# A change to a kernel

A Trainium2 kernel in raw Bass. Each change is traced through the code before it is run; then its result is given, and at the end why.

## The inputs

From the reference program:

~~~python
D_MODEL = 1024
BATCH = 1
SEQ = 512
DEPTH = 2
QBLK = 128
NORM_EPS = 1e-6
ROPE_BASE = 10000.0
MAX_POS_OFFSET = 4096
A_HEADS = 8
A_HEAD_DIM = 64
IDX_HEADS = 4
IDX_DIM = 64
DSA_TOPK = 256
A_WIDTH = A_HEADS * A_HEAD_DIM
B_HEADS = 4
B_QK_DIM = 64
B_V_DIM = 128
RET_CHUNK = 128
B_WIDTH = B_HEADS * B_V_DIM
C_HEADS = 4
C_QK_DIM = 64
C_V_DIM = 128
C_WIDTH = C_HEADS * C_V_DIM
D_HEADS = 8
D_NOPE_DIM = 64
D_ROPE_DIM = 32
D_V_DIM = 64
D_Q_LORA = 256
D_KV_LORA = 128
D_WIDTH = D_HEADS * D_V_DIM
EVEN_MIX_WIDTH = A_WIDTH + B_WIDTH
ODD_MIX_WIDTH = C_WIDTH + D_WIDTH
EVEN_WIDTHS = (A_WIDTH, A_WIDTH, A_WIDTH, A_WIDTH,
               IDX_HEADS * IDX_DIM, IDX_DIM, IDX_HEADS,
               B_HEADS * B_QK_DIM, B_HEADS * B_QK_DIM,
               B_WIDTH, B_WIDTH)
ODD_WIDTHS = (C_HEADS * 2 * C_QK_DIM, C_HEADS * 2 * C_QK_DIM,
              C_WIDTH, C_WIDTH,
              D_Q_LORA, D_KV_LORA, D_ROPE_DIM, D_WIDTH)
EVEN_IN = sum(EVEN_WIDTHS)
DEPTH_2 = 1
def setup_inputs(seed=0):
    out = dict(first_inputs(seed))
    for name, value in second_inputs(seed + 1).items():
        if name != "x":
            out[name + "_2"] = value
    return out
def setup_inputs(seed=0):
    import zlib
    import numpy as np
    out = dict(_drawn_inputs(seed))
    spreads = {}
    factors = {'diff_subln': 24.474,
     'mla_q_norm': 8.0,
     'mla_kv_norm': 8.0,
     'ffn1_norm_2': 4.303,
     'mix_norm_2': 2.78,
     'hgrn_lb_logits_2': 5.255,
     'hgrn_out_norm_2': 6.952,
     'gdn_out_norm_2': 5.898,
     'ffn2_norm_2': 4.919}
    for name, (base, spread) in spreads.items():
        noise = np.random.default_rng([zlib.crc32(name.encode()), seed]).standard_normal(out[name].shape)
        drawn = base * np.exp(spread * noise) if base else spread * noise
        out[name] = __import__('jax').numpy.asarray(drawn.astype(out[name].dtype))
    for name, factor in factors.items():
        out[name] = (out[name] * factor).astype(out[name].dtype)
    return out
~~~

## The kernel

This version passes the check below. Parts that the changes do not touch are left out, as marked.

~~~python
from contextlib import ExitStack
import numpy as np
import concourse.bass as bass
from concourse import mybir
F32 = mybir.dt.float32
I32 = mybir.dt.int32
ALU = mybir.AluOpType
ACT = mybir.ActivationFunctionType
AX = mybir.AxisListType
P = 128
T = 512
NT = T // P
# ... lines 13 to 26 left out
B_H, B_K, B_V = 4, 64, 128
EV = dict(aq=0, ak=512, av=1024, ag=1536, iq=2048, ik=2304, iw=2368, bq=2372, bk=2628, bv=2884, bg=3396)
C_H, C_K, C_V = 4, 64, 128
M_H, M_N, M_R, M_V = 8, 64, 32, 64
M_QL, M_KL = 256, 128
M_Q = M_N + M_R
# ... lines 33 to 47 left out
def constants():
# ... lines 49 to 64 left out
    gam = 1.0 - 2.0 ** (-5.0 - np.arange(B_H))
# ... lines 66 to 147 left out
class Program:
    def __init__(self, nc, ctx, A, out, stages):
# ... lines 150 to 161 left out
        self.row = sb("norm_row", [P, D])
# ... lines 163 to 168 left out
        sem = lambda name: ctx.enter_context(nc.semaphore(name))
        self.sem = sem
# ... lines 171 to 199 left out
        self.steps = {"dve": sem("dve_step"), "act": sem("act_step"), }
        self.step_n = {"dve": 0, "act": 0}
# ... lines 202 to 232 left out
        self.probs_ready = sem("probs_ready")
        self.queries_rotated = sem("queries_rotated")
# ... lines 235 to 240 stand in the diff
        self.softplus_exp = sem("softplus_exp")
        self.softplus_in = sem("softplus_in")
# ... lines 243 to 248 left out
        self.cum_scaled = sem("cum_scaled")
        self.decays_beta = sem("decays_beta")
        self.decays_used = sem("decays_used")
        self.products_ready = sem("products_ready")
# ... lines 253 to 286 left out
    def const(self, name, n=None):
        a, b = self.const_at[name]
        return self.consts[:, a:b]
# ... lines 290 to 303 left out
        bank = among[at % len(among)]
# ... lines 305 to 307 left out
    def bank(self, key):
        return self.psum[:, self.jobs[key][0], :]
    def turn(self, key):
        return self.jobs[key][1]
    def full_of(self, key):
        return self.bank_full[self.jobs[key][0]]
    def free_of(self, key):
        return self.bank_free[self.jobs[key][0]]
    def one_more(self, who):
        self.step_n[who] += 1
        return self.steps[who]
# ... lines 319 to 327 left out
def pe_transpose(K, pe, key, src, n_cols=P):
    bank = K.next_bank(key)
# ... lines 330 to 334 left out
def pe_token_major(K, pe, key, act, n_cols, k0=0, nk=KD, col=0, blk=None, started=False, tiles=range(NT)):
    slot = K.ring[:, blk % SLOTS]
    for t in tiles:
        bank = K.next_bank((key, t))
# ... lines 339 to 346 left out
def pe_feature_major(K, pe, key, act, cols, blk, started=False):
    slot = K.ring[:, blk % SLOTS]
    for n, c in enumerate(cols):
        bank = K.next_bank((key, n))
# ... lines 351 to 357 left out
def pe_square(K, pe, key, act, after=None):
# ... lines 359 to 362 left out
def pe_square_half(K, pe, key, act, blk, half, k0, nk, after=None):
    slot = K.ring[:, blk % SLOTS]
    for t in range(NT):
        bank = pe_fresh(K, pe, (key, half, t))
# ... lines 367 to 374 left out
    K.banks_in_turn = LOW_BANKS
# ... lines 376 to 379 left out
        bank = pe_fresh(K, pe, (key, 0, t))
# ... lines 381 to 384 left out
    K.banks_in_turn = HIGH_BANKS
# ... lines 386 to 393 left out
    K.banks_in_turn = ALL_BANKS
# ... lines 395 to 399 left out
def pair(ap):
    return ap.rearrange("p (q t) -> p q t", q=2)
def quarters(K, blk, nk, inner=None):
# ... lines 403 to 420 left out
def pe_seven(K, pe, key, blk, nk, act, weights, tokens, token_major, inner=None, late_sums=False):
# ... lines 422 to 431 left out
        bank = pe_fresh(K, pe, (key, name))
# ... lines 433 to 447 left out
def dve_weight_sums(K, dve, blk, nk, weights, used, inner=None):
# ... lines 449 to 459 left out
def dve_token_sums(K, dve, act, nk, tokens, but_last=False, used=None):
# ... lines 461 to 477 left out
def dve_product(K, dve, key, name, out, other, op=ALU.add, scale=None, keep=False):
    key = (key, name)
    bank = K.bank(key)
    if len(out.shape) == 3:
        bank = pair(bank)
    dve.wait_ge(K.full_of(key), K.turn(key))
    if scale is None:
        ins = dve.tensor_tensor(out, other, bank, op)
    else:
        ins = dve.scalar_tensor_tensor(out, bank, scale, other, ALU.mult, ALU.add)
# ... lines 488 to 496 left out
def dve_seven_added(K, dve, key, quarter, copied, base, scale, between=None, finish=None):
# ... lines 498 to 520 left out
def dve_seven_fresh(K, dve, key, quarter, base, between=None):
# ... lines 522 to 532 left out
def mean_square(K, t, half=None):
# ... lines 534 to 537 left out
    elif s in ("ffn1", "ffn2"):
# ... lines 539 to 542 left out
def pe_next_norm(K, pe, s, same_banks=False):
    rows = scaled_rows(K, s)
    def turn(t):
        K.norm_n["pe"] += 1
        pe.wait_ge(K.rows_scaled, K.norm_n["pe"])
        for half in range(2):
            key = (s, "next", t, half)
            bank = K.next_bank(key, (K.jobs[((s, "out"), half, t)][0],) if same_banks else None)
            if K.turn(key) > 1:
                pe.wait_ge(K.free_of(key), K.turn(key) - 1)
            for c in range(4):
                kt = 4 * half + c
                last = pe.transpose(bank[:, c * P:(c + 1) * P], rows[:, t, kt * P:(kt + 1) * P], K.const("ident"))
            last.then_inc(K.full_of(key), 1)
    def after(t):
# ... lines 558 to 571 left out
def act_deviation(K, act, at, t, shifted):
    act.wait_ge(K.means_shifted, shifted)
    act.activation(K.stat[:, at + 12 + t:at + 13 + t], K.stat[:, at + 2 * t + 1:at + 2 * t + 2], ACT.Sqrt,
                   bias=K.stat[:, at + 8 + t:at + 9 + t]).then_inc(K.deviations, 1)
# ... lines 576 to 579 left out
        ins = act.activation(K.h_t[:, c, t * P:(t + 1) * P], K.bank(key)[:, c * P:(c + 1) * P], ACT.Copy,
                             scale=K.gains[:, gain + c:gain + c + 1])
# ... lines 582 to 669 left out
def pe_setup(K, pe, s):
# ... lines 671 to 673 left out
    bank = K.next_bank("gains")
    n = GAIN_COUNT
    pe.transpose(bank[:, 0:n], stage[0:n, 0, :], K.const("ident")[0:n, 0:n]).then_inc(K.full_of("gains"), 1)
    after = pe_next_norm(K, pe, "setup")
# ... lines 678 to 681 left out
def act_setup(K, act, s):
# ... lines 683 to 689 left out
    for t in range(NT):
# ... lines 691 to 694 left out
        act.activation(K.stat[:, 140 + t:141 + t], mean_square(K, t, 1), ACT.Sqrt,
                       bias=K.eps[:, 0:1]).then_inc(K.deviations, 1)
# ... lines 697 to 759 left out
        ins = dve.tensor_scalar(red[:, n, :], red[:, n, :], -3.1415925, None, ALU.max)
# ... lines 761 to 781 left out
    V = {}
# ... lines 783 to 794 left out
    V = ffn_views(K)
# ... lines 796 to 814 left out
    V = ffn_views(K)
# ... lines 816 to 825 left out
    before = ((s, FFN_BLOCKS - 1), "p2")
# ... lines 827 to 831 left out
        before = ((s, "out", n), "p2")
# ... lines 833 to 870 left out
    V = ffn_views(K)
# ... lines 872 to 931 left out
def over(ap, n, axis=1):
    shape = list(ap.shape)
    shape.insert(axis, n)
    return ap.unsqueeze(axis).to_broadcast(shape)
def attention_buffers(K, at):
    masked, at = K.carve(at, 2, T)
# ... lines 938 to 940 left out
def pe_attention(K, pe, tag, steps, bufs, beside=None, together=1):
# ... lines 942 to 974 left out
def act_attention(K, act, tag, steps, bufs, beside=None, ahead=None):
    masked, probs, probs_t = bufs
    n_steps, base = len(steps), K.att_base[tag]
    for n in range(n_steps + 1):
        if ahead:
            ahead(n)
        if n < n_steps:
# ... lines 982 to 985 left out
            act.activation(probs[:, n % 2, 0:nk], masked[:, n % 2, 0:nk], ACT.Exp,
                                  bias=K.stat[:, 20 + n % 4:21 + n % 4], scale=steps[n]["scale"],
# ... lines 988 to 998 left out
def dve_attention(K, dve, tag, steps, bufs, beside=None, together=1):
    masked, _, _ = bufs
# ... lines 1001 to 1004 left out
        bank = K.bank((tag, "s", n))
# ... lines 1006 to 1018 left out
        bank = K.bank((tag, "o", i))
# ... lines 1020 to 1092 left out
    V, e = {}, 0
# ... lines 1094 to 1096 left out
        V[name], e = K.carve(e, *shape)
# ... lines 1098 to 1103 left out
        V[name], e = K.carve(e, *shape)
# ... lines 1105 to 1116 left out
def even_steps(K, V):
    steps = []
    for ct in range(A_H // 2):
        for i, par in ((i, par) for i in range(NT) for par in range(2)):
            h, p, nk = 2 * ct + par, 64 * par, (i + 1) * P
            steps.append(dict(q=V["aq_t"][p:p + 64, ct, i * P:nk], k=V["ak_t"][p:p + 64, ct, 0:nk],
                              v=lambda kb, h=h: V["av"][:, kb, h * 64:(h + 1) * 64],
                              bias=V["select"][:, i - 1, 0:nk] if i else K.const("causal")[:, T - nk:T],
# ... lines 1125 to 1133 left out
        bank = K.next_bank(key, HIGH_BANKS)
# ... lines 1135 to 1139 left out
    V = even_views(K)
    K.banks_in_turn = LOW_BANKS
# ... lines 1142 to 1144 left out
    bank = pe_fresh(K, pe, (s, "ik"))
# ... lines 1146 to 1152 left out
    bank = pe_fresh(K, pe, (s, "ik2"))
    pe.matmul(bank[64:128, :], K.const("ident")[0:64, 0:64], V["ik_t"][0:64, 0, :], start=True,
              stop=True).then_inc(K.full_of((s, "ik2")), 1)
    bank = pe_fresh(K, pe, (s, "iw"))
# ... lines 1157 to 1178 left out
    K.banks_in_turn = LOW_BANKS
# ... lines 1180 to 1184 left out
        K.banks_in_turn = SIDE_BANKS
# ... lines 1186 to 1204 left out
        K.banks_in_turn = LOW_BANKS
    pe_attention(K, pe, "a", even_steps(K, V), V["att"], beside, 2)
    K.banks_in_turn = ALL_BANKS
# ... lines 1208 to 1218 left out
    bank = pe_fresh(K, pe, (s, "u", t))
# ... lines 1220 to 1251 left out
    V = even_views(K)
# ... lines 1253 to 1317 left out
        act.activation(even_quarter(V, EVEN_STREAMS[b], 1, 0), pair(K.bank(key)), ACT.Copy, scale=-1.0).then_inc(K.free_of(key), 1)
# ... lines 1319 to 1371 left out
    V = even_views(K)
# ... lines 1373 to 1446 left out
        ins = dve.tensor_tensor(m, m, V["bg"][:, t, :], ALU.mult)
# ... lines 1448 to 1458 left out
    ins = dve.tensor_tensor(V["kz"][:, t, :].rearrange("p (h c) -> p h c", h=B_H),
                            k.rearrange("p (h c) -> p h c", h=B_H), over(K.const("zeta"), 64, 2), ALU.mult)
# ... lines 1461 to 1463 left out
    bank = K.bank((s, "u", t))
# ... lines 1465 to 1500 left out
    V, e = {}, 0
# ... lines 1502 to 1505 left out
        V[name], e = K.carve(e, *shape)
# ... lines 1507 to 1511 left out
        V[name], e = K.carve(e, *shape)
# ... lines 1513 to 1524 left out
def diff_steps(K, V):
    steps = []
    for h in range(C_H):
        for i in range(NT):
            for half, out in ((0, "o1"), (1, "o2")):
                p, nk = 64 * half, (i + 1) * P
                steps.append(dict(q=V["cq_t"][p:p + 64, h, i * P:nk], k=V["ck_t"][p:p + 64, h, 0:nk],
                                  v=lambda kb, h=h: V["cv"][:, kb, h * P:(h + 1) * P],
                                  bias=K.const("causal")[:, T - nk:T], scale=C_K ** -0.5,
                                  out=V[out][:, i, h * P:(h + 1) * P]))
    return steps
def mla_steps(K, V):
    steps = []
    for h in range(M_H):
        for i in range(NT):
            nk = (i + 1) * P
            steps.append(dict(q=V["q_t"][0:M_Q, h % 4, i * P:nk], k=V["k_t"][0:M_Q, h % 4, 0:nk],
                              v=lambda kb, h=h: V["v"][:, kb, h * M_V:(h + 1) * M_V],
                              bias=K.const("causal")[:, T - nk:T], scale=M_Q ** -0.5,
# ... lines 1544 to 1553 left out
    V = odd_views(K)
# ... lines 1555 to 1574 left out
    K.banks_in_turn = LOW_BANKS
# ... lines 1576 to 1595 left out
        K.banks_in_turn = SIDE_BANKS
# ... lines 1597 to 1607 left out
        K.banks_in_turn = LOW_BANKS
# ... lines 1609 to 1643 left out
def act_odd(K, act, s):
    V = odd_views(K)
    for t in range(NT):
        key = ((s, "lat"), t)
        act.wait_ge(K.full_of(key), K.turn(key))
        act.copy(V["lat"][:, t, :], K.bank(key)[:, 0:M_QL + M_KL + M_R]).then_inc(K.free_of(key), 1)
# ... lines 1650 to 1654 left out
    act.activation(K.stat[:, 48:52], K.stat[:, 40:44], ACT.Sqrt, bias=K.eps[:, 0:1], scale=1.0 / M_QL).then_inc(K.one_more("act"), 1)
    act.activation(K.stat[:, 52:56], K.stat[:, 44:48], ACT.Sqrt, bias=K.eps[:, 0:1], scale=1.0 / M_KL).then_inc(K.latent_squares, 1)
    for name in ODD_BLOCKS:
        key = ((s, name), "p1")
        act.wait_ge(K.full_of(key), K.turn(key))
        act.copy(odd_quarter(V, name)(0, 0), pair(K.bank(key))).then_inc(K.free_of(key), 1)
        if name == "cq":
            for c in range(3):
# ... lines 1663 to 1665 left out
                act.activation(V["lat_t"][:, c, :], K.bank(key), ACT.Copy, scale=K.gains[:, gain:gain + 1]).then_inc(K.free_of(key), 1)
# ... lines 1667 to 1673 left out
    def beside_mla(n):
        h = (n + 5) // 4
        if 2 <= h < M_H and n % 4 == 3:
            act.wait_ge(K.full_of((s, "q_t", h)), K.turn((s, "q_t", h)))
            act.copy(V["q_t"][0:M_Q, h % 4, :], K.bank((s, "q_t", h))[0:M_Q, :]).then_inc(K.free_of((s, "q_t", h)), 1)
        h = (n + 4) // 4
        if 2 <= h < M_H and n % 4 == 0:
            act.wait_ge(K.full_of((s, "k_t", h)), K.turn((s, "k_t", h)))
            act.copy(V["k_t"][0:M_Q, h % 4, :], K.bank((s, "k_t", h))[0:M_Q, :]).then_inc(K.free_of((s, "k_t", h)), 1)
# ... lines 1683 to 1707 left out
def act_odd_stream(K, act, s, V, tile):
# ... lines 1709 to 1711 left out
    act.copy(V[name][:, t, :], K.bank(key)).then_inc(K.free_of(key), 1)
# ... lines 1713 to 1716 left out
def act_latents_up(K, act, s, V):
    for t in range(NT):
        for n, (c0, c1) in enumerate(((0, 512), (512, 768))):
            key = (s, "uq", t, n)
            act.wait_ge(K.full_of(key), K.turn(key))
            act.copy(V["qd"][:, t, c0:c1], K.bank(key)[:, 0:c1 - c0]).then_inc(K.free_of(key), 1)
    for t in range(NT):
        for n in range(2):
# ... lines 1725 to 1729 left out
            act.copy(full, bank[:, :, 0:M_N]).then_inc(K.one_more("act"), 1)
            act.copy(values, bank[:, :, M_N:M_N + M_V]).then_inc(K.free_of(key), 1)
def dve_odd(K, dve, s):
    V = odd_views(K)
# ... lines 1734 to 1751 left out
    def beside_diff(n):
# ... lines 1753 to 1760 left out
        if n in range(8, 12):
# ... lines 1762 to 1767 left out
            dve.tensor_copy(full[:, :, M_N:M_Q], rope.to_broadcast([P, M_H, M_R])).then_inc(
# ... lines 1769 to 1814 left out
    V = {}
# ... lines 1816 to 1844 left out
    V["y_h"], e = K.carve(e, NT, D)
    return V
# ... lines 1847 to 1854 stand in the diff
    for name, shape in (("state_s", (4, P)), ("decayed", (4, P)), ("resid", (4, P)), ("v_new", (4, P)),
                        ("q_state", (4, P)), ("kte", (2 * 4, P))):
        V[name], e = K.carve(e, *shape)
# ... lines 1858 to 1860 left out
        V[name], e = K.carve(e, n)
# ... lines 1862 to 1870 left out
def pe_mix(K, pe, s):
    V = mix_views(K)
    pe.wait_ge(K.taps_landed, 16)
    bank = pe_fresh(K, pe, (s, "taps"))
    pe.transpose(bank[:, 0:P], K.conv_w[:], K.const("ident")).then_inc(K.full_of((s, "taps")), 1)
# ... lines 1876 to 1881 left out
    for g in range(2):
        blk = K.next_block()
        pe.wait_ge(K.weight_landed[blk % SLOTS], K.landed_at[blk])
        pe_token_major(K, pe, (s, "hi", g), K.h_t, 512, blk=blk, tiles=HGRN_FIRST[g])
        rest = HGRN_REST[g]
        for lv in range(LEVELS):
# ... lines 1888 to 1896 left out
            if lv < len(rest):
# ... lines 1898 to 1901 left out
                pe_token_major(K, pe, (s, name, g), K.h_t, 512, blk=blk, tiles=[t])
# ... lines 1903 to 1937 left out
    K.banks_in_turn = LOW_BANKS
# ... lines 1939 to 1964 left out
    bank = pe_fresh(K, pe, (s, "gab"))
# ... lines 1966 to 1970 left out
def pe_delta_inputs_turned(K, pe, s, V):
    pe.wait_ge(K.free_of((s, "gab")), K.turn((s, "gab")))
    bank = pe_fresh(K, pe, (s, "gab_t"))
    raw = V["gd_raw"].rearrange("p t c -> p (t c)")
    pe.transpose(bank[:, 0:P], raw, K.const("ident")).then_inc(K.full_of((s, "gab_t")), 1)
def pe_hgrn_scores(K, pe, key, left, right, rows, ahead):
    bank = pe_fresh(K, pe, key)
# ... lines 1978 to 1984 left out
    K.banks_in_turn = WORK_BANKS
    pe.wait_ge(K.hgrn_k_to_end, g + 1)
    for h in range(4):
        bank = pe_fresh(K, pe, (s, "ke", g, h))
# ... lines 1989 to 2006 left out
        bank = pe_fresh(K, pe, (s, "hd", g, j))
# ... lines 2008 to 2013 left out
        bank = pe_fresh(K, pe, (s, "ho", g, j))
# ... lines 2015 to 2020 left out
    K.banks_in_turn = ALL_BANKS
# ... lines 2022 to 2026 left out
        bank = K.next_bank((key, n), FILL_BANKS)
# ... lines 2028 to 2041 left out
        bank = K.next_bank((key, t), FILL_BANKS)
# ... lines 2043 to 2065 left out
        bank = K.next_bank((key, name), FILL_BANKS)
# ... lines 2067 to 2084 left out
def pe_fresh(K, pe, key):
    bank = K.next_bank(key)
    if K.turn(key) > 1:
        pe.wait_ge(K.free_of(key), K.turn(key) - 1)
    return bank
def pe_gdn(K, pe, s, V):
    K.banks_in_turn = SIDE_BANKS
    pe.wait_ge(K.gdn_decays, 1)
    bank = pe_fresh(K, pe, (s, "gam"))
# ... lines 2094 to 2100 stand in the diff
        pe_gdn_prepare(K, pe, s, V, g, fill)
        pe_gdn_inverse_and_state(K, pe, s, V, g, fill)
# ... lines 2103 to 2106 left out
    K.banks_in_turn = ALL_BANKS
# ... lines 2108 to 2120 left out
def pe_gdn_prepare(K, pe, s, V, g, fill):
    c_qk = V["c_qk"][:, 4 * (g % 2):4 * (g % 2) + 4, :]
    for n in range(4):
        pe.wait_ge(K.squared, 4 * g + n + 1)
        bank = pe_fresh(K, pe, (s, "sums", g, n))
        pe.matmul(bank, K.const("ones"), gdn_squares(V, n), start=True, stop=True).then_inc(K.full_of((s, "sums", g, n)), 1)
    pe_take(fill, 6 if g else 8)
# ... lines 2128 to 2134 stand in the diff
            ts = slice(j * P, (j + 1) * P)
            for m in range(2):
# ... lines 2137 to 2146 left out
def gdn_squares(V, n):
    return V["sq" if n < 2 else "c_v"][:, n % 2, :]
# ... lines 2149 to 2159 stand in the diff
    pe.wait_ge(K.blocks_solved, 2 * g + 1)
    banks = [pe_fresh(K, pe, (s, "x5", g, p)) for p in range(2)]
# ... lines 2162 to 2172 left out
    turned = pe_fresh(K, pe, (s, "t5", g))
    banks = [pe_fresh(K, pe, (s, "r5", g, p)) for p in range(2)]
    for u in units:
        ins = pe.matmul(turned[b, 32 * u:32 * u + 32], V["block_t"][b, u, :], x5[b, u, :], start=True, stop=True)
# ... lines 2177 to 2186 left out
    def x6(bank, u):
        return pe.matmul(bank[64:128, 64 * (u % 8):64 * (u % 8) + 64], lower[0:64, u, 64:128], tt[0:64, u, :],
                         start=True, stop=True)
    def r6(bank, u):
        return pe.matmul(bank[0:64, 64 * (u % 8):64 * (u % 8) + 64], V["x6"][64:128, u, :], rr[64:128, u, 64:128],
                         start=True, stop=True)
    bank = pe_fresh(K, pe, (s, "x6", g, 0))
# ... lines 2194 to 2201 left out
    below, above = pe_fresh(K, pe, (s, "x6", g, 1)), pe_fresh(K, pe, (s, "r6", g, 0))
    for u in units[0:8]:
        last = x6(below, u + 8), r6(above, u)
    last[0].then_inc(K.full_of((s, "x6", g, 1)), 1)
    last[1].then_inc(K.full_of((s, "r6", g, 0)), 1)
# ... lines 2207 to 2209 left out
    bank = pe_fresh(K, pe, (s, "r6", g, 1))
    for u in units[8:16]:
        last = r6(bank, u)
    last.then_inc(K.full_of((s, "r6", g, 1)), 1)
    pe_take(fill, 2)
    pe.wait_ge(K.blocks_placed, 6 * g + 6)
    for p in range(2):
        pe.wait_ge(K.free_of((s, "r5", g, p)), K.turn((s, "r5", g, p)))
        pe.wait_ge(K.free_of((s, "r6", g, p)), K.turn((s, "r6", g, p)))
# ... lines 2219 to 2221 left out
    for j in range(NT):
# ... lines 2223 to 2237 left out
        bank = pe_fresh(K, pe, (s, "vn", g, j))
# ... lines 2239 to 2256 left out
        pe.wait_ge(K.products_ready, g + 1)
        bank = pe_fresh(K, pe, (s, "do", g, j))
# ... lines 2259 to 2264 left out
def act_mix(K, act, s):
    V = mix_views(K)
    act.wait_ge(K.full_of((s, "taps")), K.turn((s, "taps")))
    act.copy(K.conv_w[:], K.bank((s, "taps"))[:, 0:P]).then_inc(K.free_of((s, "taps")), 1)
    act.wait_ge(K.lb_shifted, 1)
    act.activation(V["lb"][:, 2:4, :], V["lb"][:, 0:2, :], ACT.Exp).then_inc(K.lb_exps, 1)
    for g in range(2):
# ... lines 2272 to 2278 left out
        if g == 0:
# ... lines 2280 to 2284 left out
            act.copy(K.stat[:, 72:73], K.stat[:, 73:74]).then_inc(K.hgrn_queries, 1)
# ... lines 2286 to 2288 left out
        for lv in range(LEVELS + 2):
            if lv < LEVELS:
                act.wait_ge(K.hgrn_diffs, g * LEVELS + lv + 1)
                w = V["w"][:, lv % 2, :]
                act.activation(w, w, ACT.Exp).then_inc(K.hgrn_decays, 1)
            for t in HGRN_TILES_AFTER[lv]:
                if t < NT:
                    act.wait_ge(K.full_of(((s, "hi", g), t)), K.turn(((s, "hi", g), t)))
                    act.copy(V["v"][:, t, :], K.bank(((s, "hi", g), t))).then_inc(K.free_of(((s, "hi", g), t)), 1)
# ... lines 2298 to 2304 left out
        act.activation(V["w"][:, 0, :], V["b"].rearrange("p h t -> p (h t)"), ACT.Exp).then_inc(K.one_more("act"), 1)
        act.activation(V["b_end"][:, 0, :], V["b"].rearrange("p h (c i) -> p (h c) i", i=CH)[:, :, CH - 1],
                                     ACT.Exp).then_inc(K.one_more("act"), 1)
        act.wait_ge(K.steps["act"], K.step_n["act"])
        act.activation(V["w"][:, 1, :], V["w"][:, 1, :], ACT.Exp).then_inc(K.hgrn_end_decays, 1)
        for h in range(4):
            act.wait_ge(K.full_of((s, "ke", g, h)), K.turn((s, "ke", g, h)))
            act.copy(V["k"][:, h, :], K.bank((s, "ke", g, h))).then_inc(K.free_of((s, "ke", g, h)), 1)
        if g == 0:
            act.wait_ge(K.hgrn_queries_used, 1)
            for h in range(4):
                act.wait_ge(K.full_of(((s, "hq", 1), h)), K.turn(((s, "hq", 1), h)))
                act.copy(V["q"][:, h, :], K.bank(((s, "hq", 1), h))).then_inc(K.free_of(((s, "hq", 1), h)), 1)
# ... lines 2318 to 2331 left out
        act.activation(K.stat[:, 96:112], K.stat[:, 80:96], ACT.Sqrt, bias=K.eps[:, 0:1], scale=1.0 / P).then_inc(K.hgrn_squares, 1)
# ... lines 2333 to 2335 left out
    for kt in range(KD):
        act.wait_ge(K.full_of((s, "o_t", kt)), K.turn((s, "o_t", kt)))
        act.copy(V["o_t"][:, kt, :], K.bank((s, "o_t", kt))).then_inc(K.free_of((s, "o_t", kt)), 1)
        act.wait_ge(K.free_of((s, "o_t", kt)), K.turn((s, "o_t", kt)))
    act_gate(K, act, V["gate_y"], (s, "gate_h", 1), 1, (2, 3))
    for half in range(2):
        key = ((s, "y_h", half), "p1")
        act.wait_ge(K.full_of(key), K.turn(key))
        act.copy(V["y"][:, 0:2, half * BANK:half * BANK + HALF], pair(K.bank(key))).then_inc(K.free_of(key), 1)
        key = (s, "gab_t" if half else "gab")
        act.wait_ge(K.full_of(key), K.turn(key))
        act.copy(V["gd_raw"].rearrange("p t c -> p (t c)"), K.bank(key)[:, 0:P]).then_inc(K.free_of(key), 1)
    act.drain().then_inc(K.phase_met, 1)
    act.wait_ge(K.phase_met, K.phase_end("act"))
    raw, gd = V["gd_raw"], V["gd"]
    act.wait_ge(K.softplus_in, 1)
    act.activation(gd[:, 2, :].rearrange("p (t v) -> p t v", t=NT), raw[:, :, 16:32], ACT.Sigmoid).then_inc(K.one_more("act"), 1)
    act.activation(gd[:, 3, :], gd[:, 1, :], ACT.Abs).then_inc(K.one_more("act"), 1)
    act.wait_ge(K.steps["act"], K.step_n["act"])
    act.activation(gd[:, 3, :], gd[:, 3, :], ACT.Exp, scale=-1.0).then_inc(K.one_more("act"), 1)
    act.activation(V["sc16"], K.small_rows[:, 384:400], ACT.Exp).then_inc(K.softplus_exp, 1)
    act.wait_ge(K.softplus_one, 1)
    act.activation(gd[:, 3, :], gd[:, 3, :], ACT.Ln).then_inc(K.softplus_ln, 1)
    act_gdn(K, act, s, V)
    for n in range(4):
        key = ((s, "y_g", n), "p1")
        act.wait_ge(K.full_of(key), K.turn(key))
        if n < 2:
            act.copy(V["y2"][:, 0:2, n * BANK:n * BANK + HALF], pair(K.bank(key))).then_inc(K.free_of(key), 1)
        else:
# ... lines 2366 to 2368 left out
            act.copy(V["copied2"], K.bank(key)).then_inc(K.free_of(key), 1)
    for kt in range(KD):
# ... lines 2371 to 2373 left out
        act.copy(K.h_t[:, kt, :], K.bank((s, "y_t", kt))).then_inc(K.free_of((s, "y_t", kt)), 1)
# ... lines 2375 to 2377 left out
def act_gate(K, act, dst, key, half, tiles=range(NT)):
    for t in tiles:
        act.wait_ge(K.full_of((key, t)), K.turn((key, t)))
        act.activation(dst[:, t, half * 512:(half + 1) * 512], K.bank((key, t)), ACT.Sigmoid).then_inc(K.free_of((key, t)), 1)
# ... lines 2382 to 2388 stand in the diff
        if n:
            act_gdn_conv_silu(K, act, s, V, 0, n - 1)
# ... lines 2391 to 2407 left out
def act_gdn_pad(K, act, s, V, g, n):
# ... lines 2409 to 2413 left out
    act.copy(V["pad"][:, n % 2, 3:T + 3], K.bank(key)).then_inc(K.one_more("act"), 1)
    if c >= 2:
        act.wait_ge(K.conv_silu, c - 1)
    act.activation(V["acc"][:, n % 2, :], K.bank(key), ACT.Copy, scale=conv_tap(K, g, n, 3)).then_inc(K.free_of(key), 1)
# ... lines 2418 to 2438 left out
def act_gdn_outputs(K, act, s, V, g):
# ... lines 2440 to 2442 left out
    for n in range(4):
        dst = V["og_s"][:, n, :] if g < 3 else V["og_t"][:, 12 + n, :]
        act.wait_ge(K.full_of((s, "og_t", g, n)), K.turn((s, "og_t", g, n)))
# ... lines 2446 to 2455 stand in the diff
        key = (s, "sums", g, n)
        act.wait_ge(K.full_of(key), K.turn(key))
        act.activation(gdn_squares(V, n), K.bank(key), ACT.Ln, bias=K.eps[:, 0:1]).then_inc(K.free_of(key), 1)
    for n in range(4):
        key = (s, "sums", g, n)
        act.wait_ge(K.free_of(key), K.turn(key))
        act.activation(gdn_squares(V, n), gdn_squares(V, n), ACT.Exp, scale=-0.5).then_inc(K.inverse_norms, 1)
# ... lines 2463 to 2469 left out
    for m in range(2):
        act.wait_ge(K.full_of((s, "k_tok", g, m)), K.turn((s, "k_tok", g, m)))
        src = K.bank((s, "k_tok", g, m)).rearrange("p (t c) -> p t c", t=NT)
        act.copy(V["k_tok"][:, :, m * P:(m + 1) * P], src).then_inc(K.free_of((s, "k_tok", g, m)), 1)
# ... lines 2474 to 2483 left out
def act_gdn_values(K, act, s, V, g, n):
    act.wait_ge(K.full_of((s, "v_tok", g, n)), K.turn((s, "v_tok", g, n)))
    src = K.bank((s, "v_tok", g, n)).rearrange("p (t c) -> p t c", t=NT)
    act.copy(V["v_tok"][:, :, n * P:(n + 1) * P], src).then_inc(K.free_of((s, "v_tok", g, n)), 1)
def act_gdn_inverse_and_state(K, act, s, V, g):
    key = (s, "x5", g, 0)
    act.wait_ge(K.full_of(key), K.turn(key))
    act.copy(V["x5"][32:64].rearrange("p u c -> p (u c)"), K.bank(key)[32:64, :]).then_inc(K.free_of(key), 1)
    key = (s, "t5", g)
    act.wait_ge(K.full_of(key), K.turn(key))
    act.activation(V["tt"][32:64, :, 0:32], K.bank(key)[32:64, :].rearrange("p (u c) -> p u c", c=32), ACT.Copy,
# ... lines 2495 to 2497 left out
    act.activation(V["rr"][0:32, :, 32:64], K.bank(key)[0:32, :].rearrange("p (u c) -> p u c", c=32), ACT.Copy,
# ... lines 2499 to 2502 left out
    act.copy(V["x6"][64:128, 0:8, :].rearrange("p u c -> p (u c)"), K.bank(key)[64:128, :]).then_inc(K.free_of(key), 1)
# ... lines 2504 to 2513 left out
    for j in range(NT):
        col = j * 16 + 4 * g
# ... lines 2516 to 2527 left out
        act.copy(V["v_new"].rearrange("p v t -> p (v t)"), K.bank(key)).then_inc(K.free_of(key), 1)
# ... lines 2529 to 2541 left out
    act.activation(K.stat[:, 96:112], K.stat[:, 80:96], ACT.Sqrt, bias=K.eps[:, 0:1], scale=1.0 / P).then_inc(K.output_deviations, 1)
def act_gdn_keys_to_end(K, act, s, V, g, j):
    if g or j >= 2:
        before = (g, j - 2) if j >= 2 else (g - 1, j + 2 if j == 0 else 1)
# ... lines 2546 to 2549 left out
    col = j * 16 + 4 * g
    for v in range(4):
        ins = act.activation(V["kte"][:, 4 * (j % 2) + v, :], V["k_tok"][:, j, (v // 2) * P:(v // 2 + 1) * P], ACT.Copy,
                             scale=V["gd"][:, 6, col + v:col + v + 1])
# ... lines 2554 to 2564 left out
def dve_mix(K, dve, s):
    V = mix_views(K)
# ... lines 2567 to 2581 left out
    for g in range(2):
# ... lines 2583 to 2615 left out
        def scores(lv):
            if lv == 0:
                key, bank = banked(LEVELS)
                dve.tensor_tensor(near, bank, over(K.const("diagonal"), 4 * NT), ALU.mult).then_inc(K.free_of(key), 1)
# ... lines 2620 to 2639 left out
        key, bank = banked(LEVELS - 1)
# ... lines 2641 to 2645 left out
        dve.tensor_tensor(V["w"][:, 1, :].rearrange("p (c i) -> p c i", i=CH),
                                 ends[:, :, CH - 1:CH].to_broadcast([P, 4 * NC, CH]), ends, ALU.subtract).then_inc(K.hgrn_to_end, 1)
# ... lines 2648 to 2699 left out
    raw, gd = V["gd_raw"], V["gd"]
    g4 = lambda i: gd[:, i, :].rearrange("p (t v) -> p t v", t=NT)
    dve.tensor_tensor(g4(1), raw[:, :, 0:16], over(K.small_rows[:, 400:416], NT), ALU.add).then_inc(K.softplus_in, 1)
    dve.wait_ge(K.softplus_exp, 1)
    dve.tensor_scalar(gd[:, 3, :], gd[:, 3, :], 1.0, None, ALU.add).then_inc(K.softplus_one, 1)
    dve.wait_ge(K.softplus_ln, 1)
    dve.scalar_tensor_tensor(gd[:, 3, :], gd[:, 1, :], 0.0, gd[:, 3, :], ALU.max, ALU.add).then_inc(K.one_more("dve"), 1)
    dve.wait_ge(K.steps["dve"], K.step_n["dve"])
    dve.tensor_tensor(g4(3), g4(3), over(V["sc16"], NT), ALU.mult).then_inc(K.one_more("dve"), 1)
    dve.wait_ge(K.steps["dve"], K.step_n["dve"])
    dve.tensor_scalar(gd[:, 0, :], gd[:, 3, :], -1.0, None, ALU.mult).then_inc(K.gdn_decays, 1)
# ... lines 2711 to 2744 left out
def dve_head_norm(K, dve, o, col, gain, gate, squares, n_squares, done):
# ... lines 2746 to 2748 left out
    for t in range(NT):
        for h in range(4):
            n = t * 4 + h
            x = o[:, t, col + h * P:col + (h + 1) * P]
# ... lines 2753 to 2755 left out
    for t in range(NT):
        x = o[:, t, col:col + 512]
        ins = dve.tensor_tensor(x, x, gate[:, t, :], ALU.mult)
# ... lines 2759 to 2763 left out
def dve_gdn(K, dve, s, V):
    gd = V["gd"]
    dve.memset(V["pad"][:, :, 0:3], 0.0).then_inc(K.delta_entered, 1)
    dve.wait_ge(K.free_of((s, "gam")), K.turn((s, "gam")))
    dve.tensor_scalar(gd[:, 7, :], gd[:, 4, :], -1.0, None, ALU.mult).then_inc(K.one_more("dve"), 1)
    dve.tensor_tensor(gd[:, 6, :], gd[:, 6, :], gd[:, 2, :], ALU.mult).then_inc(K.one_more("dve"), 1)
# ... lines 2770 to 2776 left out
def dve_gdn_conv(K, dve, s, V, g, n):
    key = ((s, "gqk", g), n) if n < 4 else ((s, "gv", g), n - 4)
    dve.wait_ge(K.free_of(key), K.turn(key))
    acc, x = V["acc"][:, n % 2, :], V["pad"][:, n % 2, :]
    for i in range(2):
# ... lines 2782 to 2796 stand in the diff
    dve.wait_ge(K.steps["dve"], K.step_n["dve"])
    for t in range(NT):
# ... lines 2799 to 2801 left out
            ins = dve.scalar_tensor_tensor(x, x, K.stat[:, 112 + n:113 + n], V["z"][:, t, h * P:(h + 1) * P], ALU.mult, ALU.mult)
            ins.then_inc(K.outputs_gated if n == 15 else K.one_more("dve"), 1)
# ... lines 2804 to 2812 stand in the diff
    dve.tensor_tensor(V["masked"][:, j % 2, :].rearrange("p (m w) -> p m w", m=2),
                      K.bank(key).rearrange("p (m w) -> p m w", m=2), over(K.const("pair"), 2), ALU.mult).then_inc(K.free_of(key), 1)
    dve.wait_ge(K.steps["dve"], K.step_n["dve"])
    dve.wait_ge(K.free_of(key), K.turn(key))
    two = lambda w: masked[:, :, w, :].unsqueeze(2).to_broadcast([P, 2, 2, P])
    by_head = lambda ap: ap.rearrange("p (m r) t -> p m r t", r=2)
    if j == 0 and g:
        dve.wait_ge(K.full_of((s, "og_t", g - 1, 3)), K.turn((s, "og_t", g - 1, 3)))
# ... lines 2821 to 2830 stand in the diff
        c = V["c_qk"][:, 4 * (g % 2) + n, :]
# ... lines 2832 to 2839 stand in the diff
    dve_gdn_conv(K, dve, s, V, g, 5)
    bm, bt = V["bm"], V["bt"]
    dve.wait_ge(K.blocks_gathered, 16 * (g + 1))
    units = V["diag"].rearrange("p u c -> p c u").unsqueeze(2).to_broadcast([P, 32, 2, 4 * NT])
# ... lines 2844 to 2846 left out
    for j in range(31):
        rows, cols = 31 - j, min(j + 1, 16)
        column = bm[:, 32 * j + j + 1:32 * j + 32].unsqueeze(2).to_broadcast([P, rows, cols])
        row = over(bt[:, 16 * j:16 * j + cols], rows)
        outer = V["bx"][:, 0:rows * cols].rearrange("p (i c) -> p i c", c=cols)
        rest = bt[:, 16 * (j + 1):512].rearrange("p (i c) -> p i c", c=16)[:, :, 0:cols]
        dve.tensor_tensor(outer, column, row, ALU.mult).then_inc(K.one_more("dve"), 1)
# ... lines 2854 to 2859 left out
def dve_gdn_inverse_and_state(K, dve, s, V, g):
# ... lines 2861 to 2866 left out
    dve.tensor_scalar(V["rr"][64:96, :, 96:128], K.bank(key)[64:96, :].rearrange("p (u c) -> p u c", c=32), -1.0, None,
# ... lines 2868 to 2872 left out
    key = (s, "r6", g, 1)
    dve.wait_ge(K.full_of(key), K.turn(key))
    dve.tensor_scalar(V["rr"][0:64, 8:16, 64:128], K.bank(key)[0:64, :].rearrange("p (u c) -> p u c", c=64), -1.0, None,
                      ALU.mult).then_inc(K.free_of(key), 1)
    state, decayed = V["state_s"], V["decayed"]
    for j in range(NT):
        col = j * 16 + 4 * g
        if j:
            key = (s, "ks", g, j)
            dve.wait_ge(K.full_of(key), K.turn(key))
            for v in range(4):
                ins = dve.scalar_tensor_tensor(V["resid"][:, v, :], K.bank(key)[:, v * P:(v + 1) * P],
                                               V["gd"][:, 7, col + v:col + v + 1], V["v_tok"][:, j, v * P:(v + 1) * P],
                                               ALU.mult, ALU.add)
                ins.then_inc(K.free_of(key) if v == 3 else K.residual_ready, 1)
            if j < NT - 1:
                ends = V["gd"][:, 5, col:col + 4].unsqueeze(2).to_broadcast([P, 4, P])
# ... lines 2890 to 2893 left out
        elif g < 3:
# ... lines 2895 to 2908 left out
def dve_gdn_output(K, dve, s, V, g, j):
# ... lines 2910 to 2912 left out
    if j:
        dve.wait_ge(K.free_of((s, "qs", g, j)), K.turn((s, "qs", g, j)))
# ... lines 2915 to 2922 stand in the diff
    for g in range(4):
        if g:
            pool.wait_ge(K.free_of(("mix", "og_t", g - 1, 3)), K.turn(("mix", "og_t", g - 1, 3)))
# ... lines 2926 to 2928 left out
        for h in range(2):
            ones = K.halves[:, h:h + 1].to_broadcast([P, 16])
            pool.tensor_copy(V["bt"][:, 256 * h:256 * (h + 1):17], ones).then_inc(K.identity_set, 1)
        pool.wait_ge(K.identity_set, 3 * (g + 1))
        for j in range(NT):
            pool.wait_ge(K.lower_ready, NT * g + j + 1)
            for b in range(4):
                rows, units = slice(32 * b, 32 * b + 32), slice(4 * j, 4 * j + 4)
                pool.tensor_copy(V["diag"][rows, units, :], V["lower"][rows, units, rows]).then_inc(K.blocks_gathered, 1)
        pool.wait_ge(K.blocks_solved, 2 * g + 1)
        for b in range(2):
            rows = slice(32 * b, 32 * b + 32)
            pool.tensor_copy(V["tt"][rows, :, rows], V["block"][rows]).then_inc(K.blocks_placed, 1)
        pool.wait_ge(K.blocks_solved, 2 * g + 2)
# ... lines 2943 to 2948 stand in the diff
def sp_final(K, sp):
    final = final_rows(K)
# ... lines 2951 to 2954 left out
PE_STAGES = {"even": pe_even, "odd": pe_odd, "ffn1": pe_ffn, "mix": pe_mix, "ffn2": pe_ffn}
ACT_STAGES = {"even": act_even, "odd": act_odd, "ffn1": act_ffn, "mix": act_mix, "ffn2": act_ffn}
DVE_STAGES = {"even": dve_even, "odd": dve_odd, "ffn1": dve_ffn, "mix": dve_mix, "ffn2": dve_ffn}
STAGES = ("even", "odd", "ffn1", "mix", "ffn2")
ROW_OF = {"even": ("post_norm", 0), "odd": ("post_norm", 1)}
def build(nc, A, out, stages=STAGES):
    with ExitStack() as ctx:
        K = Program(nc, ctx, A, out, stages)
        K.eps = ctx.enter_context(nc.sbuf_tensor("eps", [P, 1], F32))
        K.trig = ctx.enter_context(nc.sbuf_tensor("trig", [P, 2, NT * 48], F32))
        K.gd_raw = ctx.enter_context(nc.sbuf_tensor("delta_raw", [P, NT, 32], F32))
        K.halves = ctx.enter_context(nc.sbuf_tensor("block_halves", [P, 2], F32))
# ... lines 2967 to 2972 stand in the diff
        K.norm_n = {"pe": 0}
        K.added = {"act": 0, "shifts": 0}
        K.outs_n = 0
        K.squared_n = 0
        K.following = {s: (stages[n + 1] if n + 1 < len(stages) else None) for n, s in enumerate(stages)}
        K.rows_landed = 0
        K.rows_used = 0
        K.att_base, base = {}, 0
# ... lines 2981 to 3001 left out
        def _(sp):
            sp_setup(K, sp)
            for i, blk in enumerate(K.blocks):
# ... lines 3005 to 3009 left out
                for at, src in blk:
                    if at == "uq":
                        dst = slot[:, 0:3, :].rearrange("p a b -> p (a b)").rearrange("p (k c) -> p k c", k=2)
                    elif at == "ukv":
# ... lines 3014 to 3019 left out
        def _(pool):
            rows = [ROW_OF[s] for s in stages if s in ROW_OF] + [("final_norm_2", None)]
            for n, (name, i) in enumerate(rows):
# ... lines 3023 to 3036 left out
                pool.dma_start(K.row[:], src.to_broadcast([P, D])).then_inc(K.row_landed, 16)
# ... lines 3038 to 3055 left out
~~~

## The check

Each version is built for the chip and then run in the instruction-level simulator with its race detector on. The run must end, and the outputs must be finite and agree with the reference within bounds. A version can fail by a data race, a semaphore race, a deadlock, NaN or inf, wrong values, a read of memory that it has not written, or a refusal by the build. The simulator fills memory that was never written with NaN and refuses most reads of bytes that still belong to an earlier tile.

## Change 1, to the kernel above

~~~diff
--- before.py
+++ after.py
@@ -235,6 +235,10 @@
         self.retention_states = sem("retention_states")
         self.rotated = sem("rotated")
         self.row_used = sem("row_used")
+        self.gam_spilled = sem("gam_spilled")
+        self.gam_rows = sem("gam_rows")
+        self.rows_limited = sem("rows_limited")
+        self.decays_ready = sem("decays_ready")
         self.streams_joined = sem("streams_joined")
         self.x_reloaded = sem("x_reloaded")
         self.scores_masked = sem("scores_masked")
@@ -1847,8 +1851,8 @@
 def gdn_views(K, V):
     e = 0
     for name, shape in (("c_qk", (2 * 4, T)), ("v_tok", (NT, 512)), ("k_tok", (NT, 256)), ("lower", (4 * NT, P)),
-                        ("rr", (4 * NT, P)), ("tt", (4 * NT, 64)), ("qk", (4 * NT, P)), ("decay", (2, 512)),
-                        ("masked", (2, 512)), ("cums", (2, 512)), ("z", (NT, 512)), ("pad", (2, T + 3)),
+                        ("rr", (4 * NT, P)), ("tt", (4 * NT, 64)), ("qk", (4 * NT, P)), ("decay", (NT, 512)),
+                        ("masked", (2, 512)), ("z", (NT, 512)), ("pad", (2, T + 3)),
                         ("acc", (2, T)), ("c_v", (2, T)), ("sq", (2, T)), ("og_s", (4, T)), ("gd", (8, 64))):
         V[name], e = K.carve(e, *shape)
     serial = e
@@ -2094,7 +2098,8 @@
     K.banks_in_turn = WORK_BANKS
     pe.matmul(bank[:, 0:64], K.const("cum"), V["gd"][:, 0, :], start=True, stop=True)
     pe.matmul(bank[:, 64:128], K.const("ones"), V["gd"][:, 0, :], start=True, stop=True)
-    pe.matmul(bank[:, 128:192], K.const("after"), V["gd"][:, 0, :], start=True, stop=True).then_inc(K.full_of((s, "gam")), 1)
+    pe.matmul(bank[:, 128:192], K.const("after"), V["gd"][:, 0, :], start=True, stop=True)
+    pe.matmul(bank[0:64, 256:256 + P], V["gd"][:, 0, :], K.const("cum"), start=True, stop=True).then_inc(K.full_of((s, "gam")), 1)
     fill = pe_gdn_stream(K, pe, s)
     pe_take(fill, FIRST_LEAD)
     for g in range(4):
@@ -2128,7 +2133,6 @@
     if g:
         pe_gdn_outputs(K, pe, s, V, g - 1)
     for pair in ((0, 1), (2, 3)):
-        pe_gdn_decays(K, pe, s, V, g, pair)
         pe.wait_ge(K.unit_vectors, 4 * g + 4)
         for j in pair:
             bank = pe_fresh(K, pe, (s, "kq", g, j))
@@ -2149,11 +2153,6 @@
 def pe_gdn_values(K, pe, s, V, g, n):
     pe.wait_ge(K.conv_silu, 8 * g + 5 + n)
     pe_transpose(K, pe, (s, "v_tok", g, n), lambda t: V["c_v"][:, n % 2, t * P:(t + 1) * P])
-def pe_gdn_decays(K, pe, s, V, g, tiles):
-    for j in tiles:
-        pe.wait_ge(K.cum_scaled, NT * g + j + 1)
-        bank = pe_fresh(K, pe, (s, "diff", g, j))
-        pe.matmul(bank, K.const("after"), V["cums"][:, j % 2, :], start=True, stop=True).then_inc(K.full_of((s, "diff", g, j)), 1)
 def pe_gdn_inverse_and_state(K, pe, s, V, g, fill):
     lower, rr, tt, x5 = V["lower"], V["rr"], V["tt"], V["x5"]
     units = range(4 * NT)
@@ -2382,7 +2381,12 @@
 def act_gdn(K, act, s, V):
     bank = K.bank((s, "gam"))
     act.wait_ge(K.full_of((s, "gam")), K.turn((s, "gam")))
+    act.copy(V["masked"][0:64, 0, 0:P], bank[0:64, 256:256 + P]).then_inc(K.one_more("act"), 1)
+    act.activation(V["gd"][:, 1, :], bank[:, 0:64], ACT.Copy, scale=-1.0).then_inc(K.one_more("act"), 1)
+    act.copy(V["gd"][:, 3, :], bank[:, 0:64]).then_inc(K.one_more("act"), 1)
     act.activation(V["gd"][:, 4:7, :].rearrange("p a b -> p (a b)"), bank[:, 0:192], ACT.Exp).then_inc(K.free_of((s, "gam")), 1)
+    act.wait_ge(K.steps["act"], K.step_n["act"])
+    act.dma_start(K.gam_dram.rearrange("a (c t) -> (a c) t", t=P), V["masked"][0:64, 0, 0:P]).then_inc(K.gam_spilled, 16)
     for n in range(5):
         if n < 4:
             act_gdn_pad(K, act, s, V, 0, n)
@@ -2446,10 +2450,12 @@
         act.activation(dst, K.bank((s, "og_t", g, n)), ACT.Copy,
                        scale=K.gains[:, gain:gain + 1]).then_inc(K.free_of((s, "og_t", g, n)), 1)
 def act_gdn_decay(K, act, s, V, g, j):
-    act.wait_ge(K.full_of((s, "diff", g, j)), K.turn((s, "diff", g, j)))
-    if j >= 2:
-        act.wait_ge(K.decays_used, 3 * g + j - 1)
-    act.activation(V["decay"][:, j % 2, :], K.bank((s, "diff", g, j)), ACT.Exp).then_inc(K.free_of((s, "diff", g, j)), 1)
+    col = j * 16 + 4 * g
+    act.wait_ge(K.rows_limited, NT * g + j + 1)
+    for v in range(4):
+        row = V["decay"][:, j, v * P:(v + 1) * P]
+        ins = act.activation(row, row, ACT.Exp, bias=V["gd"][:, 1, col + v:col + v + 1])
+    ins.then_inc(K.decays_ready, 1)
 def act_gdn_prepare(K, act, s, V, g):
     act_gdn_pad(K, act, s, V, g, 4)
     for n in range(4):
@@ -2782,15 +2788,13 @@
         dve.scalar_tensor_tensor(acc, x[:, i:T + i], conv_tap(K, g, n, i), acc, ALU.mult, ALU.add).then_inc(K.one_more("dve"), 1)
         dve.wait_ge(K.steps["dve"], K.step_n["dve"])
     dve.scalar_tensor_tensor(acc, x[:, 2:T + 2], conv_tap(K, g, n, 2), acc, ALU.mult, ALU.add).then_inc(K.conv_done, 1)
-def dve_gdn_cums(K, dve, s, V, g, j):
-    if j >= 2:
-        dve.wait_ge(K.full_of((s, "diff", g, j - 2)), K.turn((s, "diff", g, j - 2)))
-    elif g:
-        dve.wait_ge(K.full_of((s, "diff", g - 1, j + 2)), K.turn((s, "diff", g - 1, j + 2)))
+def dve_gdn_limits(K, dve, s, V, g, j):
     col = j * 16 + 4 * g
-    rates = V["gd"][:, 0, col:col + 4].unsqueeze(2).to_broadcast([P, 4, P])
-    dve.tensor_tensor(V["cums"][:, j % 2, :].rearrange("p (v t) -> p v t", v=4), over(K.const("cum"), 4), rates,
-                      ALU.mult).then_inc(K.cum_scaled, 1)
+    rows = V["decay"][:, j, :].rearrange("p (v t) -> p v t", v=4)
+    limits = V["gd"][:, 3, col:col + 4].unsqueeze(2).to_broadcast([P, 4, P])
+    if j == 0:
+        dve.wait_ge(K.gam_rows, 16 * (g + 1))
+    dve.tensor_tensor(rows, rows, limits, ALU.min).then_inc(K.rows_limited, 1)
 def dve_gdn_outputs(K, dve, s, V, g):
     dve.wait_ge(K.output_deviations, g + 1)
     dve.reciprocal(K.stat[:, 112:128], K.stat[:, 96:112]).then_inc(K.one_more("dve"), 1)
@@ -2804,9 +2808,9 @@
 def dve_gdn_products(K, dve, s, V, g, j):
     col = j * 16 + 4 * g
     beta = V["gd"][:, 2, col:col + 4].unsqueeze(2).to_broadcast([P, 4, P])
-    decay = V["decay"][:, j % 2, :].rearrange("p (v t) -> p v t", v=4)
+    decay = V["decay"][:, j, :].rearrange("p (v t) -> p v t", v=4)
     masked = V["masked"][:, j % 2, :].rearrange("p (m w t) -> p m w t", m=2, w=2)
-    dve.wait_ge(K.free_of((s, "diff", g, j)), K.turn((s, "diff", g, j)))
+    dve.wait_ge(K.decays_ready, NT * g + j + 1)
     dve.tensor_tensor(decay, decay, beta, ALU.mult).then_inc(K.one_more("dve"), 1)
     key = (s, "kq", g, j)
     dve.wait_ge(K.full_of(key), K.turn(key))
@@ -2821,10 +2825,10 @@
     ins = dve.tensor_tensor(by_head(V["lower"][:, 4 * j:4 * j + 4, :]), two(0), by_head(decay), ALU.mult)
     ins.then_inc(K.lower_ready, 1)
     ins = dve.tensor_tensor(by_head(V["qk"][:, 4 * j:4 * j + 4, :]), two(1), by_head(decay), ALU.mult)
-    ins.then_inc(K.products_ready if j == NT - 1 else K.decays_used, 1)
+    ins.then_inc(K.products_ready if j == NT - 1 else K.one_more("dve"), 1)
 def dve_gdn_prepare(K, dve, s, V, g):
-    dve_gdn_cums(K, dve, s, V, g, 0)
-    dve_gdn_cums(K, dve, s, V, g, 1)
+    dve_gdn_limits(K, dve, s, V, g, 0)
+    dve_gdn_limits(K, dve, s, V, g, 1)
     if g:
         dve_gdn_outputs(K, dve, s, V, g - 1)
     for n in range(4):
@@ -2832,8 +2836,8 @@
         scale = DK ** -0.5 if n < 2 else 1.0
         dve.wait_ge(K.inverse_norms, 4 * g + n + 1)
         dve.scalar_tensor_tensor(c, gdn_squares(V, n), scale, c, ALU.mult, ALU.mult).then_inc(K.unit_vectors, 1)
-    dve_gdn_cums(K, dve, s, V, g, 2)
-    dve_gdn_cums(K, dve, s, V, g, 3)
+    dve_gdn_limits(K, dve, s, V, g, 2)
+    dve_gdn_limits(K, dve, s, V, g, 3)
     for j in range(NT):
         dve_gdn_products(K, dve, s, V, g, j)
     dve_gdn_conv(K, dve, s, V, g, 4)
@@ -2915,8 +2919,13 @@
         dve.tensor_tensor(o, V["q_state"].rearrange("p v t -> p (v t)"), K.bank(key), ALU.add).then_inc(K.free_of(key), 1)
     else:
         dve.tensor_copy(o, K.bank(key)).then_inc(K.free_of(key), 1)
+def pool_gdn_rows(K, pool, V, g):
+    rows = K.gam_dram.rearrange("a (j g c) -> a g j c", j=NT, g=4)[:, g]
+    pool.dma_start(V["decay"], rows.to_broadcast([P, NT, 512])).then_inc(K.gam_rows, 16)
 def pool_gdn(K, pool, V):
     pool.wait_ge(K.delta_entered, 1)
+    pool.wait_ge(K.gam_spilled, 16)
+    pool_gdn_rows(K, pool, V, 0)
     pool.memset(V["rr"], 0.0).then_inc(K.triangles_zeroed, 1)
     pool.memset(V["tt"], 0.0).then_inc(K.triangles_zeroed, 1)
     pool.wait_ge(K.triangles_zeroed, 2)
@@ -2943,6 +2952,9 @@
         for b in (2, 3, 0, 1):
             rows = slice(32 * b, 32 * b + 32)
             pool.tensor_copy(V["rr"][rows, :, rows], V["block_t"][rows]).then_inc(K.blocks_placed, 1)
+        if g < 3:
+            pool.wait_ge(K.free_of(("mix", "r6", g, 1)), K.turn(("mix", "r6", g, 1)))
+            pool_gdn_rows(K, pool, V, g + 1)
     pool.wait_ge(K.outputs_spilled, 48)
     pool.wait_ge(K.delta_done, 1)
     pool.dma_start(V["og_t"][:, 0:12, :], K.og_dram[:, 0:12, :]).then_inc(K.outputs_reloaded, 16)
@@ -2967,6 +2979,7 @@
         K.sc16 = ctx.enter_context(nc.sbuf_tensor("delta_rates", [P, 16], F32))
         K.y_dram = nc.dram_tensor("y_spill", [P, NT, D], F32).ap() if "mix" in stages else None
         if "mix" in stages:
+            K.gam_dram = nc.dram_tensor("decay_rows", [1, 64 * P], F32).ap()
             K.og_dram = nc.dram_tensor("outputs_spill", [P, 2 * KD, T], F32).ap()
         K.y_spilled, K.y_reloaded = K.sem("y_spilled"), K.sem("y_reloaded")
         K.lam = ctx.enter_context(nc.sbuf_tensor("lam", [P, 8], F32))
~~~

### Trace

1. Hunks in order.
   - Program: four semaphores, `gam_spilled`, `gam_rows`, `rows_limited`, `decays_ready`.
   - `gdn_views`: `decay` goes from (2, 512) to (NT, 512), and `cums` (2, 512) goes.
   - `pe_gdn`: a fourth matmul into the `gam` bank, `[0:64, 256:384]`, now carries the full increment.
   - `pe_gdn_prepare`: the `pe_gdn_decays` call goes, and so do the function and its `diff` banks.
   - `act_gdn`: copies to `masked[0:64, 0, 0:P]`, `gd[:, 1]` and `gd[:, 3]`, then a DMA to `gam_dram`.
   - `act_gdn_decay`: in-place Exp with bias from `gd[:, 1]`.
   - `dve_gdn_limits` replaces `dve_gdn_cums`.
   - `dve_gdn_products`: `decay` indexed by j, a wait on `decays_ready`, and `one_more("dve")` in place of `decays_used`.
   - `pool_gdn_rows` is called once before the loop and for g = 0, 1, 2 near the end of each trip.
   - build: `gam_dram` [1, 8192].

2. Layout. Old: decay 1024 + masked 1024 + cums 1024 = 3072 fp32. New: decay 2048 + masked 1024 = 3072. Everything from `z` on keeps its offset, so space is unchanged. `decay` covers elements 14336 to 16384, and `masked` 16384 to 17408.

3. The fourth matmul. lhsT `gd[:, 0, :]` is [128, 64] and rhs `cum` is [128, 128], so the output [64, 128] lies at partitions 0 to 63, columns 256 to 383 of a 512-column bank. Does its start clear the other three results? The Trainium skill's PSUM page says the first-matmul flag clears bits, not data, and none of the four accumulates. Matmuls complete in program order, so the increment on the last covers all four. The value at row c, column t is sum over p of gd0[p, c]·cum[p, t], the transpose of columns 0 to 63.

4. ACT writes `gd[:, 1]` and `gd[:, 3]`. Could DVE still be reading their softplus contents? DVE reads slot 1 in the `ALU.max` instruction and waits on its step; the last read of slot 3 is the instruction writing `gd[:, 0]`, which increments `gdn_decays`. PE waits `K.gdn_decays, 1` before the matmuls, and ACT waits for the full bank. Both slots are dead by then. Later printed uses, apart from this change's own, touch 0, 2 and 4 to 7.

5. The spill. Three `one_more("act")` increments precede `act.wait_ge(K.steps["act"], K.step_n["act"])`, which is the last count; then the DMA is issued. Its source bytes are written before it reads. The destination view `(a c) t` with a = 1 is [64, 128], matching the source. All 8192 elements get values.

6. Early writing of `masked` by ACT: is the region still some earlier stage's? ACT has passed `act.wait_ge(K.phase_met, K.phase_end("act"))`. What the phase count contains is left out; pool's memset of `rr` and DVE's pad memset enter neighbouring bytes on the same footing, after `delta_entered`. No printed line shows an older reader.

7. The reload. `"a (j g c) -> a g j c"` with j = 4 and g = 4 gives c = 512, j stride 2048, g stride 512. Column j·16 + 4g + v sits at (j·16 + 4g + v)·128 = 2048j + 512g + 128v, as required. Index `[:, g]` leaves [1, 4, 512], broadcast to [128, 4, 512], the shape of `decay`. A repeated source is allowed by the DMA page. For g = 0 pool waits `gam_spilled` 16, the full count, so DRAM holds the data.

8. Values. DVE takes min(cum[t], cum[s]) and ACT forms exp of that minus cum[s]. The removed path summed rates over s < p ≤ t, and gave 0 for t ≤ s. With `gd[:, 0]` the negated softplus times an exponential, rates are at most zero and cum falls, so both give cum[t] − cum[s] above the diagonal and about 0 elsewhere. The argument never exceeds zero because −cum[s] is the exact negative of slot 3: no overflow. The difference costs only fp32 rounding of cum.

9. Counts. g = 0, j = 0: DVE waits `gam_rows` 16; `rows_limited` becomes 1; ACT waits 1. g = 1, j = 2: 4 + 2 + 1 = 7, the seventh limit. g = 3, j = 3: 16, of 16. `gam_rows` for g = 3 is 64, from four DMAs. `decays_ready` gets one increment per tile, and products wait 4g + j + 1. DVE's `gam_rows` wait at j = 0 precedes j = 1 to 3 on the same queue.

10. Can two row DMAs share `gam_rows` in flight? Pool waits `free_of(("mix", "r6", g, 1))` before issuing g + 1. DVE makes that increment in `dve_gdn_inverse_and_state`, after waiting `gam_rows` in prepare g, so only one is in flight.

11. Does DMA g + 1 overwrite `decay` while g is read? The last reader is the `qk` product at j = 3, before r6 (g, 1) on DVE. VectorE's queue is strict FIFO, and the skill describes engine increments firing on completion with the next op held until the pipe empties (for ops on the same start quadrants; r6 writes from quadrant 0 as well). ACT's exps are earlier through `decays_ready`. The r6 wait itself needs PE's work, further behind. Ordered.

12. `masked[:, 0]` is written by DVE in products (0, 0) while the spill might read it? That product follows DVE's `gam_rows` wait, which follows pool's `gam_spilled` wait. Closed.

13. RAW on gd slots: DVE's `gd[:, 3]` is behind `gam_rows`, hence ACT's step wait; ACT's `gd[:, 1]` is behind that same step wait. In-place exp follows `rows_limited`.

14. Cycles? DVE limits (g + 1, 0) need pool, which needs DVE's r6 g, earlier in DVE's order. Pool's DMA stands before the next trip's `og_t` wait. ACT decay j = 2, 3 needs limits issued after `unit_vectors`, where cums 2 and 3 stood, and the old wait on an earlier product is gone, so ACT waits for less. Pool reads `K.turn` for r6 as it does for `og_t`.

15. Besides ACT's full `diff` and DVE's free `diff`, which `rows_limited` and `decays_ready` replace, the removed waits include PE's `cum_scaled`, DVE's full `diff`, ACT's `decays_used`. They guarded `cums` and the two-slot `decay`, both gone. Fewer `next_bank` calls shift bank rotation; `pe_fresh` still waits for each bank's release. The bank sets are left out, so a cycle there cannot be shown or excluded.

16. Weighing. No fault was found. The riskiest access is the pool DMA into `decay` for g + 1, closed by `pool.wait_ge(K.free_of(("mix", "r6", g, 1)), ...)`. Residual doubt is the shifted bank rotation and the unseen phase lines. The forecast is a pass.

Verdict before the run: it passes the check (chance of passing: 82 in 100).

### Result

The version passed the check.

## Why change 1 passed

A near version produced NaN or inf:

~~~text
NonfiniteError: dt.float32@arena_set+14336:[[29824, 128], [1, 128]]_acted has 2978 nonfinite elements, 18.17626953125%
~~~

From that version to this one (the hunks that bear on the fault; 5 others are left out):

~~~diff
--- before.py
+++ after.py
@@ -2803,5 +2812,5 @@
     masked = V["masked"][:, j % 2, :].rearrange("p (m w t) -> p m w t", m=2, w=2)
     dve.wait_ge(K.decays_ready, NT * g + j + 1)
-    dve.scalar_tensor_tensor(decay, decay, 1.0, beta, ALU.min, ALU.mult).then_inc(K.one_more("dve"), 1)
+    dve.tensor_tensor(decay, decay, beta, ALU.mult).then_inc(K.one_more("dve"), 1)
     key = (s, "kq", g, j)
     dve.wait_ge(K.full_of(key), K.turn(key))
@@ -2819,4 +2828,6 @@
     ins.then_inc(K.products_ready if j == NT - 1 else K.one_more("dve"), 1)
 def dve_gdn_prepare(K, dve, s, V, g):
+    dve_gdn_limits(K, dve, s, V, g, 0)
+    dve_gdn_limits(K, dve, s, V, g, 1)
     if g:
         dve_gdn_outputs(K, dve, s, V, g - 1)
@@ -2826,4 +2837,6 @@
         dve.wait_ge(K.inverse_norms, 4 * g + n + 1)
         dve.scalar_tensor_tensor(c, gdn_squares(V, n), scale, c, ALU.mult, ALU.mult).then_inc(K.unit_vectors, 1)
+    dve_gdn_limits(K, dve, s, V, g, 2)
+    dve_gdn_limits(K, dve, s, V, g, 3)
     for j in range(NT):
         dve_gdn_products(K, dve, s, V, g, j)
~~~

The change could most easily have broken at the exponential. `row` holds cum[t] and the bias is −cum[s], so below the diagonal, where t < s, the difference is positive and can be large. `dve.tensor_tensor(rows, rows, limits, ALU.min)` caps each row at `gd[:, 3]`, the unnegated copy of the same column, and ACT waits `K.rows_limited, NT * g + j + 1` before Exp. The argument is therefore never above zero.

The near version lacked the four `dve_gdn_limits` calls, so Exp ran on uncapped rows, and it applied `ALU.min` with 1.0 afterwards. Its message names an `_acted` result at arena element 14336 with width 128: counting the carve from zero, `decay` starts there, so this is the first 128-column row of an activation, 2978 of 16384 elements nonfinite. The cap came after the overflow, and the check stopped at the activation result itself.

The reload is held by `pool.wait_ge(K.free_of(("mix", "r6", g, 1)), ...)`. The near version's run stopped at the exponential and shows nothing about that line. The deciding rule, that a nonfinite activation result fails, comes from the check and the message.

The trace in hindsight. Step 8 decided it: the argument "never exceeds zero" because the cap and the bias are copies of one column with opposite signs. Step 2's offset 14336 agrees with the message. Recounted: 3072 elements before and after, rows_limited 7 at g = 1, j = 2, gam_rows 64 at the last reload. Two steps are false in part. Step 6 puts DVE's pad memset after `delta_entered`, but that memset is the instruction that makes the increment. Steps 6 and 15 rested on left-out lines (the phase count, the bank sets); the pass settles both doubts for the simulator, not for a chip. Step 11 has the Vector rule the wrong way round: an instruction is held until all earlier ones finish when its start quadrant differs from the last, and one whose quadrants match may start earlier. Its conclusion stands, because VectorE's queue is strict FIFO and the increment that pool waits for is on r6 (g, 1), a later instruction of the same engine, so it fires on completion behind the `qk` product; the race detector accepted that order.

To carry over. When a masked sum of decays is replaced by a difference of cumulative sums, check the sign of the exponent over the discarded triangle, and that any clamp stands before the Exp rather than after it.
